# A change to a kernel

A Trainium2 kernel in Tile. Each change is traced through the code before it is run; then its result is given, and at the end why.

## The inputs

From the reference program:

~~~python
D_MODEL = 1024
BATCH = 1
SEQ = 2048
DEPTH = 1
DEC_BATCH = 1
DEC_SEQ = 32
PAST_LEN = 1024
CHUNK = 64
BAND_CHUNKS = 8
ATT_WINDOW = BAND_CHUNKS * CHUNK
A_HEADS = 8
A_HEAD_DIM = D_MODEL // 16
A_WIDTH = A_HEADS * A_HEAD_DIM
REL_MAX = 128
N_REL = (CHUNK - 1) + REL_MAX + 1
B_HEADS = 8
B_HEAD_DIM = D_MODEL // 16
B_WIDTH = B_HEADS * B_HEAD_DIM
B_QKV = 3 * B_WIDTH
CONV_W = 4
GDN_CHUNK = 64
SPLIT_SIZES = (A_WIDTH, A_WIDTH, A_WIDTH, A_WIDTH, B_QKV, B_WIDTH, B_HEADS, B_HEADS, D_MODEL, D_MODEL)
IN_DIM = 4 * A_WIDTH + B_QKV + B_WIDTH + 2 * B_HEADS + 2 * D_MODEL
ALPHA = (2 * DEPTH) ** 0.25
BETA = (8 * DEPTH) ** -0.25
LN_EPS = 1e-5
NORM_EPS = 1e-6
kernel_name = 'hybrid_chunkband_gdn_streaming_step'
~~~

The reference program's inputs, by name, type and shape:

~~~text
x_prompt: float32 [1, 2048, 1024]
x_sample: float32 [1, 32, 1024]
cache_attn_k: float32 [1, 1, 512, 8, 64]
cache_attn_v: float32 [1, 1, 512, 8, 64]
state_conv: float32 [1, 1, 3, 1536]
state_gdn: float32 [1, 1, 8, 64, 64]
ln0_g: float32 [1024]
ln0_b: float32 [1024]
w_in: float32 [1, 1024, 6160]
rel_bias: float32 [1, 8, 192]
conv_w: float32 [1, 4, 1536]
a_log: float32 [1, 8]
dt_bias: float32 [1, 8]
gdn_norm_w: float32 [1, 64]
w_branch_a: float32 [1, 512, 1024]
w_branch_b: float32 [1, 512, 1024]
w_out: float32 [1, 1024, 1024]
ln_g: float32 [1, 1024]
ln_b: float32 [1, 1024]
~~~

## The kernel

This version passes the check below. Parts that the changes do not touch are left out, as marked.

~~~python
import heapq
import math
from collections import deque
from contextlib import ExitStack
import concourse.bass as bass
import concourse.tile as tile
from concourse import mybir
from concourse._compat import with_exitstack
from concourse.masks import make_identity
F32 = mybir.dt.float32
F32R = mybir.dt.float32r
F16 = mybir.dt.float16
# ... lines 13 to 17 left out
P = 128
D = 1024
KD = D // P
SEQ = 2048
DEC = 32
T = SEQ + DEC
HALF = SEQ // 2
NH = 8
NP = NH // 2
HD = 64
CH = 64
BAND = 512
KEYS = BAND + P
NREL = 192
GCOLS = SEQ + CH
ALPHA = 2.0 ** 0.25
LN_EPS = 1e-5
NORM_EPS = 1e-6
NEG = -1e30
# ... lines 37 to 46 stand in the diff
ORDER += [(NP - 1, 3)]
MARGIN = 1.0
LEAD = 4.0
SPL = 2
XV = 2
BLOCKS = [
    [(0, 512, 0), (512, 512, 512)],
    [(0, 512, 1024), (512, 272, 1536), (784, 272, 1808)],
# ... lines 55 to 59 left out
AB_BLOCKS = [[(0, 512, 0), (512, 512, 0)], [(0, 512, 0), (512, 512, 0), (HALF, DEC, 0)]]
HCOLS = [HALF, HALF + DEC]
# ... lines 62 to 67 left out
        self.flow, self.free, self.queue = flow, [0.0] * n, deque()
# ... lines 69 to 74 left out
    def give(self):
        t = self.flow.cur.clock
        if self.queue:
            s = self.queue.popleft()
            s.clock = max(s.clock, t)
            self.flow.push(s)
        else:
            self.free.append(t)
class Mark:
    def __init__(self, flow):
        self.flow, self.at, self.queue = flow, None, []
# ... lines 86 to 92 left out
        self.at = self.flow.cur.clock
# ... lines 94 to 97 left out
class Queue:
    def __init__(self, flow):
        self.items, self.count = deque(), Gate(flow, 0)
    def put(self, x):
        self.items.append(x)
        self.count.give()
    def get(self):
        yield self.count
        return self.items.popleft()
class Flow:
# ... lines 108 to 113 left out
    def start(self, gen, at=None):
        self.push(Stream(gen, self.cur.clock if at is None else at))
# ... lines 116 to 134 left out
    def spend(self, key, cost):
        s = self.cur
        if key == "PE":
            t = s.clock if s.last == key else s.clock + HOP_PE
# ... lines 139 to 156 left out
        self.flow, self.eng, self.key, self.table = flow, eng, key, False
# ... lines 158 to 194 left out
def trunk(ctx: ExitStack, tc: tile.TileContext, x_p, x_s, cache_k, cache_v, st_conv, st_gdn,
# ... lines 196 to 199 left out
    flow = Flow()
    V = Engine(flow, nc.vector, "V")
    S = Engine(flow, nc.scalar, "S")
    G = Engine(flow, nc.gpsimd, "G")
    PE = Engine(flow, nc.tensor, "PE")
    nc.scalar.preload_act_table_set("exp_and_others")
    def dma(dst, src, eng=nc.sync):
# ... lines 207 to 270 left out
        S.activation(out=nalog[:], in_=alog[:], func=AF.Exp)
        V.tensor_scalar(out=nalog[:], in0=nalog[:], scalar1=-1.0, scalar2=None, op0=ALU.mult)
        V.tensor_scalar(out=gnw[:], in0=gnw[:], scalar1=0.5, scalar2=None, op0=ALU.mult)
# ... lines 274 to 284 left out
    wpool = front.enter_context(tc.tile_pool(name="wpool", bufs=1, side="right"))
    def rsqrt(out, in_):
        G.tensor_tensor(out=out, in0=in_, in1=mhalf[0:in_.shape[0], 0:in_.shape[1]], op=ALU.pow)
# ... lines 288 to 291 left out
    def build_h(half, xpool, nx):
# ... lines 293 to 297 left out
        tiles = [(n + P - 1) // P for n in sizes]
# ... lines 299 to 301 left out
            hT[half][b] = [hpool.tile([P, KD, w], F32R, tag=f"{x}{b}", name=f"{x}{half}{b}") for x in ("hi", "lo")]
            freed[b].done()
        def one(b, t, rows):
            c0 = t * P
            gt = half * 8 + b * 4 + t
            xt = xpool.tile([P, D], F32, tag="x", bufs=nx, name=f"x{gt}")
# ... lines 308 to 323 left out
            hi, lo = hT[half][b]
            todo = [2, 2, 2]
            def part(q):
# ... lines 327 to 378 left out
    def h_cols(half, c0, n):
        b = 0 if c0 < SPLIT else 1
        hi, lo = hT[half][b]
# ... lines 382 to 384 left out
        def __init__(self, half, src, evac=None, key=None, cols=P, blocks=None):
# ... lines 386 to 388 left out
    NRAW = 2
    raw_gate, w_gate, sig_slots = gate(NRAW), gate(2), gate(2)
    q_raw, q_w = Queue(flow), Queue(flow)
    def fetch(jobs):
        for job in jobs:
            for k0 in range(0, KD, 4):
                yield raw_gate
                raw = wpool.tile([P, 4, P], F32, tag="wraw", bufs=NRAW, name="wraw")
# ... lines 397 to 403 left out
        for c in range(2):
            yield raw_gate
            wr = wpool.tile([P, 4, P], F32, tag="wraw", bufs=NRAW, name="wr")
            wr = wr[:].rearrange("p k n -> p (k n)")
# ... lines 408 to 413 left out
    def divide():
        while True:
            job, k0, raw, t = yield from q_raw.get()
            yield t
            if k0 == 0:
                yield w_gate
                hi = wpool.tile([P, KD, P], F32R, tag="whi", bufs=2, name="whi")
# ... lines 421 to 431 left out
    def multiply():
        while True:
            some, todo = [], [(0, 0)]
            while todo:
                bi, which = todo.pop(0)
                if which == len(some):
                    some.append((yield from q_w.get()))
                    job = some[which][0]
                    if which == 0:
                        todo = [(b, w) for b in range(len(job.blocks)) for w in range(1 + job.two)][1:]
# ... lines 442 to 482 left out
        S.copy(out=hi, in_=wr)
        yield
        eng.tensor_tensor(out=lo, in0=wr, in1=hi.bitcast(F32), op=ALU.subtract)
# ... lines 486 to 488 left out
    def split_w(br, k, c, wr, t, give=None):
        yield claimed[br]
        cs = slice(c * 512, (c + 1) * 512)
        hi, lo = wres[br]
        yield from split(hi[:, k, cs], lo[:, k, cs], wr, give, V if k % 2 else G, t, w_ready[br, k, c])
    def claim_w(br):
        yield h_free[br]
        wres[br] = [hpool.tile([P, NP, D], F32R, tag=f"{x}{br}", name=f"w{x}{br}") for x in ("hi", "lo")]
# ... lines 497 to 517 left out
    def job_gate(half, br, f):
        def evac(bi, c0, n, gcol, ps):
# ... lines 520 to 526 left out
        return Job(half, [(0, w_in[32 + 8 * br + f])], evac)
    rest = [[job_gate(half, br, f) for br in range(2) for f in range(KD)] for half in range(2)]
    def phase_b(half):
        stack = ExitStack()
        bp = stack.enter_context(tc.tile_pool(name=f"bp{half}", bufs=1, reuse_waits="tile"))
        last = half == 1
        nch_all = HALF // CH + last
        done = mark()
        def chunked(ap):
            return ap.rearrange("p (c i) -> p c i", i=CH)
# ... lines 537 to 542 left out
        def diag(name, bufs):
            ts = []
            for i in range(bufs):
                t = bp.tile([P, 8, P], F32, name=f"{name}{i}")
# ... lines 547 to 553 left out
        col = bp.tile([P, 2, NP, nch_all], F32, name="col")
        negc = bp.tile([P, NP, nch_all], F32, name="negc")
# ... lines 556 to 558 left out
        def block(p, b):
# ... lines 560 to 562 left out
            k.prep, k.side = mark(), mark()
# ... lines 564 to 568 left out
            else:
                cs = slice(8 * b, 8 * b + 8)
                k.nch = 8
                k.gcol, k.beta = col[:, 0, p, cs], col[:, 1, p, cs]
                k.negc = negc[:, p, cs]
# ... lines 574 to 578 left out
        if last:
            order.append(sample)
            sample.qk = bp.tile([P, 2, NP * CH], F32, name="qk_s")
            sample.v = bp.tile([P, NP * CH], F32, name="v_s")
            sample.z = bp.tile([P, NP, DEC], F32, name="z_s")
            G.memset(sample.qk[:], 0.0)
            G.memset(sample.v[:], 0.0)
        for n, k in enumerate(order):
            k.n = n
# ... lines 588 to 601 stand in the diff
                G.memset(chunked(reset)[:, :, 0:1], 0.0)
                if n < w:
                    V.memset(t2[:, n:w], 0.0)
                a = ab[0:NH, 0:n]
                be = ab[32:40, 0:n]
                V.tensor_scalar(out=be, in0=be, scalar1=0.5, scalar2=0.5, op0=ALU.mult, op1=ALU.add)
                V.scalar_tensor_tensor(out=t1[:, 0:n], in0=a, scalar=-1.0, in1=a, op0=ALU.mult, op1=ALU.min)
                yield
                S.activation(out=t1[:, 0:n], in_=t1[:, 0:n], func=AF.Exp)
                S.activation(out=t1[:, 0:n], in_=t1[:, 0:n], func=AF.Ln, bias=one_c[0:NH])
                yield
                V.scalar_tensor_tensor(out=t2[:, 0:n], in0=a, scalar=0.0, in1=t1[:, 0:n], op0=ALU.max, op1=ALU.add)
                V.tensor_scalar(out=t2[:, 0:n], in0=t2[:, 0:n], scalar1=nalog[:], scalar2=None, op0=ALU.mult)
                V.tensor_tensor_scan(out=ab[0:NH, 0:w], data0=reset[:, 0:w], data1=t2[:, 0:w], initial=0.0,
                                     op0=ALU.mult, op1=ALU.add)
                tail_slot.give()
                yield
                t = dma(gc_dram[:, half * HALF + c0:half * HALF + c0 + w], ab[0:NH, 0:w])
                nb, cb = w // CH, c0 // CH
                yield bank["b"]
                cps = pt("b")[:, 0:nb * 40].rearrange("p (c r) -> p c r", r=40)
                for c in range(nb):
                    for h in range(2):
                        PE.matmul(cps[HS[h], c, :], ab[0:40, c * CH:(c + 1) * CH], ident[0:40, 0:40],
                                  start=True, stop=True)
                yield
                for qn, r0 in ((0, 0), (1, 32)):
                    for h in range(2):
                        V.tensor_copy(col[HS[h], qn, :, cb:cb + nb],
                                      cps[HS[h], :, r0 + h:r0 + NH:2].rearrange("p c n -> p n c"))
                bank["b"].give()
                yield
                nv = negc[:, :, cb:cb + nb]
                S.activation(out=nv, in_=col[:, 0, :, cb:cb + nb], func=AF.Exp)
# ... lines 636 to 650 stand in the diff
                yield
                V.scalar_tensor_tensor(out=ab[0:NH], in0=ps[0:NH, 0:n], scalar=dtb[:], in1=ab[0:NH], op0=ALU.add,
                                       op1=ALU.add)
                V.tensor_tensor(out=ab[32:40], in0=ps[32:40, 0:n], in1=ab[32:40], op=ALU.add)
                bank["pj"].give()
# ... lines 656 to 663 stand in the diff
            yield
            for t in range(1, 4):
                V.scalar_tensor_tensor(out=acc[:, 0:n], in0=raw[:, t:t + n], scalar=cwT[:, f, t:t + 1],
                                       in1=acc[:, 0:n], op0=ALU.mult, op1=ALU.add)
                yield
            e = bp.tile([P, 512], F32, tag="e", bufs=1, name="e")
            S.activation(out=e[:, 0:n], in_=acc[:, 0:n], func=AF.Tanh, scale=0.5)
# ... lines 671 to 677 stand in the diff
        def job_conv(p, i):
            f = 4 * i + p
            raw = raw_s = None
            def begin():
                nonlocal raw, raw_s
                raw = bp.tile([P, 3 + HALF], F32, tag="raw", bufs=2, name=f"raw{p}{i}")
                G.tensor_copy(raw[:, 0:3], carry[:, f, :])
                if last:
                    raw_s = bp.tile([P, 3 + DEC], F32, tag="raw_s", bufs=2, name=f"raws{p}{i}")
                    G.tensor_copy(raw_s[:, 0:3], carry_s[:, f, :])
            def finish(b):
                k = blocks[p][b]
                if i == 0:
                    yield qk_slots
                    k.qk = bp.tile([P, 2, 512], F32, tag="qk", bufs=NQK, name=f"qk{p}{b}")
                if i == 2:
                    yield v_slots
                    k.v = bp.tile([P, 512], F32, tag="v", bufs=2, name=f"v{p}{b}")
                yield from conv(raw[:, b * 512:b * 512 + 515], f, 512, k.qk[:, i, :] if i < 2 else k.v[:])
                if i:
                    (k.qk_ready if i == 1 else k.v_ready).done()
                if b == 1:
                    G.tensor_copy(carry[:, f, :], raw[:, HALF:HALF + 3])
                    if last:
                        G.tensor_copy(carry_s[:, f, :], raw_s[:, DEC:DEC + 3])
                        cs = slice(p * CH, p * CH + DEC)
                        yield from conv(raw_s, f, DEC, sample.qk[:, i, cs] if i < 2 else sample.v[:, cs])
                        if p == NP - 1 and i:
                            (sample.qk_ready if i == 1 else sample.v_ready).done()
                    raw_slots.give()
            def evac(bi, c0, n, gcol, ps):
                if bi == 0:
                    begin()
                m = min(n, HALF - c0)
                S.copy(out=raw[:, 3 + c0:3 + c0 + m], in_=ps[:, 0:m])
                if m < n:
                    S.copy(out=raw_s[:, 3:3 + DEC], in_=ps[:, m:n])
                bank["pj"].give()
                yield
                if bi == 0:
                    todo.put(lambda: finish(0))
                elif bi == len(BLOCKS[half]) - 1:
                    todo.put(lambda: finish(1))
            return evac, (raw_slots,)
        def job_z(p):
            def evac(bi, c0, n, gcol, ps):
                m = min(n, HALF - c0)
# ... lines 725 to 728 left out
                V.scalar_tensor_tensor(out=t[:, 0:m], in0=t[:, 0:m], scalar=1.0, in1=ps[:, 0:m],
                                       op0=ALU.add, op1=ALU.mult)
                if m < n:
                    V.scalar_tensor_tensor(out=sample.z[:, p, :], in0=t[:, m:n], scalar=1.0, in1=ps[:, m:n],
                                           op0=ALU.add, op1=ALU.mult)
# ... lines 734 to 737 left out
                if bi == 0:
                    blocks[p][0].z_ready.done()
                elif bi == len(BLOCKS[half]) - 1:
# ... lines 741 to 743 left out
            return evac, ()
        def prep():
            yield decay_done
            for k in order:
                yield e_slot
                nch = k.nch
                n = nch * CH
                gcb = k.gcb = bp.tile([P, 512], F32, tag="gcb", bufs=1, name="gcb")
                g0 = half * HALF
                for h in range(2):
                    if k.p is None:
                        src = gc_dram[:].rearrange("(p h) t -> h p t", h=2)[h:h + 1, :, SEQ:SEQ + CH]
                        t = dma(chunked(gcb[HS[h], 0:n]), src.to_broadcast([HD, NP, CH]))
                    else:
                        c0 = g0 + k.b * 512
                        t = dma(gcb[HS[h], 0:n], gc_dram[2 * k.p + h:2 * k.p + h + 1, c0:c0 + n].to_broadcast([HD, n]))
                yield t
                e_in = k.e_in = bp.tile([P, 8, HD], F32, tag="e_in", bufs=1, name="e_in")
                V.tensor_tensor(out=e_in[:, 0:nch], in0=chunked(gcb[:, 0:n]), in1=bcast(k.gcol, nch), op=ALU.subtract)
                yield
                for h in range(2):
                    G.affine_select(out=hv(e_in, h)[:, 0:nch], in_=hv(e_in, h)[:, 0:nch],
                                    pattern=[[0, nch], [1, HD]], base=0, channel_multiplier=-1,
                                    compare_op=ALU.is_ge, fill=NEG)
                yield
                S.activation(out=e_in[:, 0:nch], in_=e_in[:, 0:nch], func=AF.Exp)
                yield
                k.sc = bp.tile([P, 4, 8], F32, tag="sc", bufs=5, name="sc")
                s_k, s_l = (k.sc[:, i, 0:nch] for i in (2, 3))
                V.tensor_tensor(out=s_k, in0=chunked(gcb[:, 0:n])[:, :, CH - 1], in1=k.gcol, op=ALU.subtract)
                ex = k.ex = bp.tile([P, 512], F32, tag="ex", bufs=1, name="ex")
                S.activation(out=ex[:, 0:n], in_=gcb[:, 0:n], func=AF.Exp)
                S.activation(out=s_k, in_=s_k, func=AF.Exp)
                yield
                V.tensor_copy(s_l, chunked(ex[:, 0:n])[:, :, CH - 1])
                k.prep.done()
# ... lines 780 to 850 left out
        def local():
            for k in order:
                yield from system(k)
        def system(k):
# ... lines 855 to 862 left out
            qk, e_in, sc = k.qk, k.e_in, k.sc
# ... lines 864 to 900 left out
        def solve():
            while True:
                k, t = yield from q_sys.get()
                sys_p = bp.tile([P, 32, 32], F32, tag="sys_p", bufs=1, name="sys_p")
                sys_u = bp.tile([P, 8, 32], F32, tag="sys_u", bufs=1, name="sys_u")
                sys_t = bp.tile([P, 8, 32], F32, tag="sys_t", bufs=1, name="sys_t")
                G.memset(sys_u[:], 0.0)
                for g in range(4):
                    G.memset(sys_u[g * 32:(g + 1) * 32].rearrange("p r i -> p (r i)")[:, g::36], 1.0)
                yield t
                p0 = pd[k.n % 2][:]
                yield dma(sys_p[:].rearrange("p j i -> p (j i)"),
                          bass.AP(p0.tensor, p0.offset, [[0, 4], [1024, 32], [1, 1024]]))
                yield from substitute(sys_p, sys_u, sys_t)
                for g in range(4):
                    t = dma(ud[k.n % 2][:].rearrange("s (r g i) -> g s r i", g=4, i=32)[g], sys_u[g * 32:(g + 1) * 32])
                flow.start(inverse(k, t))
# ... lines 918 to 976 left out
        def chain():
            for k in order:
                yield k.ready
                sc, v_t = k.sc, k.v_t
                for c in range(k.nch):
                    st = k.state[c]
                    vc = v_t[:, c if k.p is None else c % 4 * 2 + c // 4, :]
                    yield bank["a"]
                    xs = pt("a")
                    PE.matmul(xs[:, 0:HD], k.kb[:, c, :], st, start=True, stop=True)
                    yield bank["a"]
                    os_ = pt("a")
                    PE.matmul(os_[:, 0:HD], k.qb[:, c, :], st, start=True, stop=False)
                    flow.cur.last = None
                    r = bp.tile([P, HD], F32, tag="r", bufs=2, name="r")
                    V.scalar_tensor_tensor(out=r[:], in0=xs[:, 0:HD], scalar=k.negc[:, c:c + 1],
                                           in1=vc, op0=ALU.mult, op1=ALU.add)
                    bank["a"].give()
                    yield bank["a"]
                    ys = pt("a")
                    PE.matmul(ys[:, 0:HD], k.ub[:, c, :], r[:], start=True, stop=True)
                    yield
                    vn = bp.tile([P, HD], F32, tag="vn", bufs=2, name="vn")
                    V.tensor_scalar(out=vn[:], in0=ys[:, 0:HD], scalar1=sc[:, 1, c:c + 1], scalar2=None, op0=ALU.mult)
                    bank["a"].give()
                    yield
                    yield bank["c"]
                    ds_ = pt("c")
                    PE.matmul(ds_[:, 0:HD], k.kdb[:, c, :], vn[:], start=True, stop=True)
                    PE.matmul(os_[:, 0:HD], k.qkb[:, c, :], vn[:], start=False, stop=True)
                    V.scalar_tensor_tensor(out=st, in0=st, scalar=sc[:, 3, c:c + 1], in1=ds_[:, 0:HD],
                                           op0=ALU.mult, op1=ALU.add)
                    bank["c"].give()
                    S.copy(out=vc, in_=os_[:, 0:HD])
                    bank["a"].give()
                    yield
                for g in (par_slots, side_slots, u_slots):
                    g.give()
                flow.start(tail(k))
        def tail(k):
            nch = k.nch
            n = nch * CH
            yield tail_slot
            sq = bp.tile([P, 512], F32, tag="po", bufs=1, name="sqo")
            S.activation(out=chunked(sq[:, 0:n]), in_=k.v_t[:, 0:nch], func=AF.Square)
            yield
            ms = bp.tile([P, 3, 8], F32, tag="ms", bufs=2, name="ms")
            m0, m1, m2 = (ms[:, i, 0:nch] for i in range(3))
            V.tensor_reduce(out=m0, in_=chunked(sq[:, 0:n]), axis=AX.X, op=ALU.add)
# ... lines 1026 to 1029 left out
            m1 = ms[:, 1, 0:nch]
# ... lines 1031 to 1033 left out
            V.tensor_scalar(out=m0, in0=m0, scalar1=1.0 / HD, scalar2=NORM_EPS, op0=ALU.mult, op1=ALU.add)
            yield
            rsqrt(m2, m0)
            yield
            V.tensor_tensor(out=m2, in0=m2, in1=m1, op=ALU.mult)
            yield
            G.tensor_tensor(out=k.v_t[:, 0:nch], in0=k.v_t[:, 0:nch], in1=bcast(m2, nch), op=ALU.mult)
            yield
            yield k.z_ready
            o = half * HALF + (k.b or 0) * 512
            if k.p is None:
                gb = bp.tile([P, NP, DEC], F32, tag="gs", bufs=1, name="gs")
                for h in range(2):
                    yield bank["a"]
                    ps = pt("a")
                    for c in range(nch):
                        PE.matmul(ps[HS[h], c * CH:(c + 1) * CH], k.v_t[HS[h], c, :], ident[HS[h], HS[h]],
# ... lines 1051 to 1055 left out
            else:
                gb = bp.tile([P, 2, 4 * CH], F32, tag="po", bufs=1, name="gb")
                cs = [slice(o + g * CH, o + (g + 4) * CH) for g in (0, 4)]
                for i in range(2):
                    t = dma(gb[HS[i]], z_dram[k.p][:, cs[i]].rearrange("(h e) t -> e h t", h=2))
# ... lines 1061 to 1065 left out
                for h in range(2):
                    zv = chunked(gb[:, h, :])
                    V.scalar_tensor_tensor(out=zv, in0=ps[:].rearrange("p (c h i) -> p h c i", h=2, i=CH)[:, h],
# ... lines 1069 to 1071 left out
                for i in range(2):
                    t = dma(g_dram[1][k.p][:, cs[i]].rearrange("(h e) t -> e h t", h=2), gb[HS[i]])
                yield t
            vt_slots.give()
            if k.p is None:
                yield
                for q in range(NP):
                    dma(g_dram[1][q][:, SEQ:T], gb[:, q, :])
            tail_slot.give()
            if k is order[-1]:
                done.done()
        def make(p, i):
# ... lines 1084 to 1090 stand in the diff
        stack = ExitStack()
        ap = stack.enter_context(tc.tile_pool(name=f"ap{half}", bufs=1, reuse_waits="tile"))
        last = half == 1
        base = BAND if last else 0
        KW = base + HALF
        done = mark()
        vf_slot, vt_slots, kst_slots, q_slots, z_slots = gate(1), gate(2), gate(2), gate(2), gate(1)
# ... lines 1098 to 1109 left out
        def biases():
            for k in pairs:
                k.bias = []
                for h in range(2):
# ... lines 1114 to 1118 left out
                    V.memset(b[0:CH, KEYS - CH:KEYS], NEG)
                    V.memset(b[CH:P, 0:CH], NEG)
                    yield
                    k.b[h].done()
        def rows_out(src, n, dst, p):
            for t in range(0, n, P):
# ... lines 1125 to 1130 left out
                S.copy(out=ro[:m], in_=ps[:m, 0:P])
# ... lines 1132 to 1135 left out
        def job_v(k):
# ... lines 1137 to 1143 left out
            def rest():
                if not last:
                    dma(v_dram[p][:], vf[:, HALF - BAND:HALF])
# ... lines 1147 to 1154 left out
                for t in range(0, KW // P, 4):
# ... lines 1156 to 1163 left out
                    S.copy(out=vt[:, t:t + 4, 0, :], in_=pv)
                    yield
                    V.tensor_tensor(out=vt[:, t:t + 4, 1, :], in0=pv, in1=vt[:, t:t + 4, 0, :], op=ALU.subtract)
# ... lines 1167 to 1169 left out
                if last:
# ... lines 1171 to 1176 left out
                    S.copy(out=k.v_s[:], in_=ps[:DEC, 0:P])
# ... lines 1178 to 1181 left out
            def evac(bi, c0, n, gcol, ps):
# ... lines 1183 to 1190 left out
        def job_k(k):
# ... lines 1192 to 1198 left out
            def evac(bi, c0, n, gcol, ps):
# ... lines 1200 to 1202 left out
                cs = slice(base + c0, base + c0 + m)
# ... lines 1204 to 1231 left out
        def job_q(k):
# ... lines 1233 to 1240 left out
            def evac(bi, c0, n, gcol, ps):
# ... lines 1242 to 1244 left out
                cs = slice(c0, c0 + m)
# ... lines 1246 to 1260 left out
        def job_z(k):
# ... lines 1262 to 1266 left out
            def evac(bi, c0, n, gcol, ps):
# ... lines 1268 to 1280 left out
        def scores(h):
            hr = HS[h]
            for k in pairs:
# ... lines 1284 to 1286 left out
                for t in range(8):
                    gt = half * 8 + t
# ... lines 1289 to 1297 left out
                    parts = [(0, nkc)] if nkc <= 512 else [(0, nkc // 2), (nkc // 2, nkc // 2)]
# ... lines 1299 to 1326 left out
        def values(h):
            hr = HS[h]
            while True:
                k, t, gt, w, sb, nk, kc = yield from q_val[h].get()
# ... lines 1331 to 1400 left out
        def sample(k):
# ... lines 1402 to 1465 left out
            V.scalar_tensor_tensor(out=ga[:], in0=ps[:, 0:DEC], scalar=0.5, in1=k.zs[:, HALF:HALF + DEC],
# ... lines 1467 to 1469 left out
            yield dma(g_dram[0][p][:, SEQ:T], ga[:])
# ... lines 1471 to 1482 left out
    def all_jobs():
        for half in range(2):
            for what in [None] * HEAD[half] + ["ab"] + ORDER:
                if what is None:
                    yield rest[half].pop(0)
                elif what == "ab":
                    yield Job(half, [(0, w_ab[:, :, 0:NH]), (32, w_ab[:, :, NH:2 * NH])], key=(1, None, 0), cols=HD,
# ... lines 1490 to 1493 left out
            for _ in range(TAIL[half]):
# ... lines 1495 to 1522 left out
    with tc.tile_pool(name="x0", bufs=1, reuse_waits="tile") as xp:
# ... lines 1524 to 1530 left out
    for half in range(2):
# ... lines 1532 to 1537 left out
        if half == 0:
            flow.start(build_h(1, ap, 4), flow.cur.clock + AHEAD)
# ... lines 1540 to 1542 left out
            stack.close()
        else:
            for p in range(NP):
                dma(ng_p[2 * p:2 * p + 2].rearrange("h k v -> (h k) v"), state[:, p, :])
                dma(ng_s[2 * p:2 * p + 2].rearrange("h k v -> (h k) v"), state_s[:, p, :])
            flow.start(carries(), flow.cur.clock + 20.0)
            flow.run(done)
            stack.close()
# ... lines 1551 to 1557 stand in the diff
        for _ in range(3):
            yield x_slots
            x_t.append(fp.tile([P, D], F32, tag="xt", bufs=3, name="wr")[:])
        def load(br, c):
            w, tiles = (w_b, m_t[3:] + x_t) if br else (w_a, [None] + m_t)
            cs = slice(c * 512, (c + 1) * 512)
            for k in range(1 - br, NP):
                wr = tiles[k][:, cs]
                t = dma(wr, w[k * P:(k + 1) * P, cs])
                flow.start(split_w(br, k, c, wr, t))
# ... lines 1568 to 1585 left out
    def last_weights():
        yield room
        x_t = []
        for _ in range(3):
            yield x_slots
            x_t.append(fp.tile([P, D], F32, tag="xt", bufs=3, name="wr")[:])
        r_t = [rowv[name][:] for name in ("l0g", "l0b", "lng", "lnb")]
        def load(k, c, half):
            cs = slice(c * 512, (c + 1) * 512)
            t = dma(half, w_out[k * P:(k + 1) * P, cs])
            flow.start(split(wo[0][k][:, cs], wo[1][k][:, cs], half, None, V if k % 2 else G, t, w_ready["o", k, c]))
            yield t - LEAD
        def row(name, src):
            for c in range(2):
                yield w_ready["o", 2 * list(rowv).index(name) + c, 0]
            t = dma(rowv[name][:], src.rearrange("(o d) -> o d", o=1).to_broadcast([P, D]))
            if name[0:2] == "l0":
                flow.start(scale(rowv[name][:], t, name == "l0b"))
# ... lines 1604 to 1609 left out
        for k in range(KD):
            yield from load(k, 0, r_t[k // 2][:, k % 2 * 512:(k % 2 + 1) * 512])
        for k in range(KD):
# ... lines 1613 to 1619 left out
        for k in range(1, KD, 2):
# ... lines 1621 to 1623 left out
        for name, src in (("lng", ln_g), ("lnb", ln_b)):
            yield from row(name, src)
        norm_ready.done()
    rows_ready, norm_ready, room, b_sent = (mark() for _ in range(4))
    g_sent = [mark(), mark()]
    FB = 256
    NB = SEQ // FB
    FW = FB + DEC
    all_done = mark()
# ... lines 1633 to 1639 stand in the diff
        m[0][p].done()
        yield
        (V if p % SPL else G).tensor_tensor(out=glo[:, p, 0:n], in0=glo[:, p, 0:n].bitcast(F32), in1=ghi[:, p, 0:n].bitcast(F32),
                        op=ALU.subtract)
        m[1][p].done()
    def load_g():
        for b in range(NB):
            c0 = b * FB
            n = FB if b < NB - 1 else FW
            yield g_slot
            for br in range(2):
                if b == 0 and br:
                    yield b_sent
                ghi = fp.tile([P, NP, FW], F32R, tag=f"ghi{br}", bufs=1, name="ghi")
                glo = fp.tile([P, NP, FW], F32R, tag=f"glo{br}", bufs=1, name="glo")
# ... lines 1655 to 1660 left out
                q_g[br].put((ghi, glo, m))
                yield
    def order(b):
        todo = [(f, br) for f in range(KD) for br in range(2)]
        if b == 0:
            todo.sort(key=lambda w: w[0] if w[0] >= SGB else w[1] - 2)
        return todo
    def merge():
        for b in range(NB):
            c0, n = b * FB, FB if b < NB - 1 else FW
            gs = [None, None]
            mh = ml = None
            m_here = mark()
            m_ready = [[mark() for _ in range(KD)] for _ in range(2)]
            def fold(f, parts, n=n, m_ready=m_ready):
# ... lines 1676 to 1694 stand in the diff
            for f, br in order(b):
                    fs = slice(f * P, (f + 1) * P)
                    parts, both = all_parts[f], all_both[f]
                    sg, t = yield from q_sg.get()
                    parts.append(sg)
                    yield bank["a"]
                    ps = pt("a")
                    if f == 0:
                        gs[br] = yield from q_g[br].get()
# ... lines 1704 to 1715 left out
                    def evac(f=f, sg=sg, ps=ps, t=t, parts=parts, both=both):
                        yield t
                        V.scalar_tensor_tensor(out=sg[:, 0:n], in0=sg[:, 0:n], scalar=1.0, in1=ps[:, 0:n],
                                               op0=ALU.add, op1=ALU.mult)
                        bank["a"].give()
                        yield
                        both[0] += 1
                        if both[0] == 2:
# ... lines 1724 to 1734 stand in the diff
                    name = ("pj", "b")[c]
                    yield bank[name]
# ... lines 1737 to 1752 stand in the diff
            n = FB if b < NB - 1 else FW
            for f, br in order(b):
                    yield sg_slots[br]
                    sg = fp.tile([P, FW], F32, tag=f"sg{br}", bufs=SGB, name="sg")
                    t = dma(sg[:, 0:n], sig_dram[br][f][:, b * FB:b * FB + n])
                    q_sg.put((sg, t))
                    if b == 0:
                        yield t - LEAD
# ... lines 1761 to 1771 stand in the diff
        w.st = fp.tile([P, 2, 6], F32, tag="fst", bufs=3, name="fst")
        yield dma(xt[:rows], x_s if rows < P else x_p[gt * P:(gt + 1) * P, :])
        yield rows_ready
        V.tensor_scalar(out=xt[:rows], in0=xt[:rows], scalar1=mv[:rows, gt, 0:1],
                        scalar2=mv[:rows, gt, 1:2], op0=ALU.subtract, op1=ALU.mult)
        yield
        eng = V if gt < XV else G
        eng.tensor_tensor(out=xt[:rows], in0=xt[:rows], in1=rowv["l0g"][:rows], op=ALU.mult)
        yield
        eng.tensor_tensor(out=xt[:rows], in0=xt[:rows], in1=rowv["l0b"][:rows], op=ALU.add)
        w.ready.done()
    def finish(w, gt, rows, c, ps, end):
# ... lines 1784 to 1791 stand in the diff
        yield
        if c == 0:
            w.half_done.done()
            return
        yield w.half_done
        m2 = fp.tile([P, 2], F32, tag="m2", bufs=2, name="m2")
        V.bn_aggr(out=m2[:rows], in_=w.st[:rows])
        V.tensor_scalar(out=m2[:rows, 1:2], in0=m2[:rows, 1:2], scalar1=LN_EPS, scalar2=None, op0=ALU.add)
# ... lines 1800 to 1812 stand in the diff
        if end:
            all_done.done()
    fp = ctx.enter_context(tc.tile_pool(name="fp", bufs=1, reuse_waits="tile"))
    wo = [[fp.tile([P, D], F32R, name=f"wo{x}{k}") for k in range(KD if x == "h" else KD - 2)] for x in "hl"]
    flow.start(weights())
    flow.start(merge())
# ... lines 1819 to 1824 stand in the diff
        rowv[name] = fr.tile([P, D], F32, name=name)
    room.done()
    flow.run(all_done)
def kernel(**inputs):
    import numpy as np
    import concourse.bacc as _bacc
    import concourse.tile as _tile
# ... lines 1832 to 1836 left out
    arrays = {
        "x_p": a["x_prompt"][0], "x_s": a["x_sample"][0],
        "cache_k": a["cache_attn_k"].reshape(BAND, 512), "cache_v": a["cache_attn_v"].reshape(BAND, 512),
        "st_conv": a["state_conv"].reshape(3, 1536), "st_gdn": a["state_gdn"].reshape(NH, HD, HD),
        "ln0_g": a["ln0_g"], "ln0_b": a["ln0_b"],
        "w_in": w[:, cols].reshape(KD, P, 48, P).transpose(2, 1, 0, 3),
        "w_ab": w[:, 4096:4112].reshape(KD, P, 16).transpose(1, 0, 2),
# ... lines 1844 to 1848 left out
    outs = [("y_p", (SEQ, D)), ("y_s", (DEC, D)), ("nk_p", (BAND, 512)), ("nv_p", (BAND, 512)),
            ("nc_p", (3, 1536)), ("ng_p", (NH, HD, HD)), ("nk_s", (DEC, 512)), ("nv_s", (DEC, 512)),
            ("nc_s", (3, 1536)), ("ng_s", (NH, HD, HD))]
# ... lines 1852 to 1858 left out
    shapes = [(1, SEQ, D), (1, DEC, D), (1, 1, BAND, NH, HD), (1, 1, BAND, NH, HD), (1, 1, 3, 1536),
              (1, 1, NH, HD, HD), (1, 1, DEC, NH, HD), (1, 1, DEC, NH, HD), (1, 1, 3, 1536), (1, 1, NH, HD, HD)]
    return tuple(r["out_" + k].reshape(s) for (k, _), s in zip(outs, shapes))
~~~

## The check

Each version is built for the chip and then run in the instruction-level simulator with its race detector on. The run must end, and the outputs must be finite and agree with the reference within bounds. A version can fail by a data race, a semaphore race, a deadlock, NaN or inf, wrong values, a read of memory that it has not written, or a refusal by the build. The simulator fills memory that was never written with NaN and refuses most reads of bytes that still belong to an earlier tile. Tile gives a tile its slot at its first write; tiles of one tag take their slots in the order in which the code first writes them, while other ready work may be reordered; a deadlock over slots is found when the kernel is built.

## Change 1, to the kernel above

~~~diff
--- before.py
+++ after.py
@@ -37,10 +37,10 @@
 PLN = 14.0 * math.log(2.0)
 VTOP = 1024.0
 NQK = 4
-HEAD, TAIL = [2, 2], [6, 6]
-AHEAD = 120.0
-HOP_PE, HOP, HOP_SAME = 0.15, 0.2, 0.12
-FILL = [1, 1, 2, 1]
+HEAD, TAIL = [3, 2], [5, 6]
+AHEAD = 140.0
+HOP_PE, HOP, HOP_SAME = 0.12, 0.2, 0.12
+FILL = [1, 2, 2, 1]
 ORDER = [(0, 0), (0, 1), (0, 2), None]
 for _p in range(1, NP):
     ORDER += [(_p, 0), (_p, 1), (_p, 2), (_p - 1, 3)] + [None] * FILL[_p]
@@ -588,14 +588,14 @@
         raw_slots, qk_slots, v_slots = gate(2), gate(NQK), gate(2)
         par_slots, side_slots, u_slots = gate(3), gate(2), gate(2)
         e_slot, tail_slot, p_slots, vt_slots = gate(1), gate(1), gate(2), gate(2)
-        todo, q_sys = Queue(flow), Queue(flow)
+        todo, decays, q_sys = Queue(flow), Queue(flow), Queue(flow)
         def job_ab():
             raw = raw_s = None
             def decay(bi, c0, n):
                 w = max(n, CH)
                 ab = raw[:, c0:c0 + w] if bi < 2 else raw_s[:, 0:w]
-                t1 = bp.tile([P, 512], F32, tag="acc", bufs=1, name="row1")[0:NH]
-                t2 = bp.tile([P, 512], F32, tag="e", bufs=1, name="row2")[0:NH]
+                t1 = bp.tile([P, 512], F32, tag="ex", bufs=1, name="row1")[0:NH]
+                t2 = bp.tile([P, 8, HD], F32, tag="e_in", bufs=1, name="row2")[0:NH].rearrange("p c i -> p (c i)")
                 yield tail_slot
                 reset = bp.tile([P, 512], F32, tag="po", bufs=1, name="reset")[0:NH]
                 G.memset(reset, 1.0)
@@ -636,15 +636,14 @@
                 V.tensor_scalar(out=nv, in0=nv, scalar1=-1.0, scalar2=None, op0=ALU.mult)
                 if bi == len(AB_BLOCKS[half]) - 1:
                     yield t
-                    raw_slots.give()
                     decay_done.done()
             def evac(bi, c0, n, gcol, ps):
                 nonlocal raw, raw_s
                 if bi == 0:
-                    raw = bp.tile([P, 3 + HALF], F32, tag="raw", bufs=2, name="ab")
+                    raw = bp.tile([P, 32, 32], F32, tag="sys_p", bufs=1, name="ab")[:].rearrange("p j i -> p (j i)")
                     G.memset(raw[0:40, 0:HALF], 0.0)
                     if last:
-                        raw_s = bp.tile([P, CH], F32, tag="raw_s", bufs=2, name="ab_s")
+                        raw_s = bp.tile([P, CH], F32, name="ab_s")
                         V.memset(raw_s[:], 0.0)
                 ab = raw[:, c0:c0 + n] if bi < 2 else raw_s[:, 0:n]
                 S.copy(out=ab[0:40], in_=ps[HD:HD + 40, 0:n])
@@ -656,8 +655,8 @@
                 yield
                 S.activation(out=ab[32:40], in_=ab[32:40], func=AF.Tanh, scale=0.5)
                 yield
-                todo.put(lambda: decay(bi, c0, n))
-            return evac, (raw_slots,)
+                decays.put(lambda: decay(bi, c0, n))
+            return evac, ()
         def conv(raw, f, n, out):
             acc = bp.tile([P, 512], F32, tag="acc", bufs=1, name="acc")
             S.activation(out=acc[:, 0:n], in_=raw[:, 0:n], func=AF.Copy, scale=cwT[:, f, 0:1])
@@ -671,7 +670,7 @@
             yield
             V.scalar_tensor_tensor(out=out, in0=e[:, 0:n], scalar=1.0, in1=acc[:, 0:n], op0=ALU.add, op1=ALU.mult)
             yield
-        def worker():
+        def worker(todo):
             while True:
                 f = yield from todo.get()
                 yield from f()
@@ -1084,7 +1083,7 @@
             if p is None:
                 return job_ab()
             return job_conv(p, i) if i < 3 else job_z(p)
-        for g in (worker(), prep(), local(), solve(), chain()):
+        for g in (worker(todo), worker(decays), prep(), local(), solve(), chain()):
             flow.start(g)
         return stack, make, done
     def phase_a(half):
@@ -1551,7 +1550,7 @@
     def weights():
         m_t = []
         for tag in ("mh", "ml"):
-            t = fp.tile([P, KD, FW], F32, tag=tag, bufs=1, name="wr")
+            t = fp.tile([P, KD, FB], F32, tag=tag, bufs=1, name="wr")
             t = t[:].rearrange("p k n -> p (k n)")
             m_t += [t[:, i * D:(i + 1) * D] for i in range(2)]
         x_t = []
@@ -1633,7 +1632,7 @@
     g_slot, m_slot, x_slots = gate(1), gate(0), gate(3)
     SGB = 3
     sg_slots = [gate(SGB), gate(SGB)]
-    q_g, q_x, q_sg = [Queue(flow), Queue(flow)], Queue(flow), Queue(flow)
+    q_g, q_x, q_sg = [Queue(flow), Queue(flow)], [Queue(flow), Queue(flow)], Queue(flow)
     def split_g(ghi, glo, p, m, n, t):
         yield t
         S.copy(out=ghi[:, p, 0:n], in_=glo[:, p, 0:n].bitcast(F32))
@@ -1676,19 +1675,23 @@
                 nonlocal mh, ml
                 if f == 0:
                     yield m_slot
-                    mh = fp.tile([P, KD, FW], F32R, tag="mh", bufs=1, name="mh")
-                    ml = fp.tile([P, KD, FW], F32R, tag="ml", bufs=1, name="ml")
+                    mh = fp.tile([P, KD, FB], F32R, tag="mh", bufs=1, name="mh")
+                    ml = fp.tile([P, KD, FB], F32R, tag="ml", bufs=1, name="ml")
                     m_here.done()
                 yield m_here
                 V.tensor_tensor(out=parts[0][:, 0:n], in0=parts[0][:, 0:n], in1=parts[1][:, 0:n], op=ALU.add)
                 yield
                 sg_slots[1].give()
-                hi = mh[:, f, 0:n]
-                S.copy(out=hi, in_=parts[0][:, 0:n])
+                eng = G if f % 2 else V
+                S.copy(out=mh[:, f], in_=parts[0][:, 0:FB])
                 m_ready[0][f].done()
                 yield
-                (G if f % 2 else V).tensor_tensor(out=ml[:, f, 0:n], in0=parts[0][:, 0:n], in1=hi.bitcast(F32),
-                                                  op=ALU.subtract)
+                eng.tensor_tensor(out=ml[:, f], in0=parts[0][:, 0:FB], in1=mh[:, f].bitcast(F32), op=ALU.subtract)
+                if n > FB:
+                    S.copy(out=ms[:, f, 0:DEC], in_=parts[0][:, FB:n])
+                    yield
+                    eng.tensor_tensor(out=ms[:, f, DEC:], in0=parts[0][:, FB:n], in1=ms[:, f, 0:DEC].bitcast(F32),
+                                      op=ALU.subtract)
                 sg_slots[0].give()
                 m_ready[1][f].done()
             all_parts, all_both = [[] for _ in range(KD)], [[0] for _ in range(KD)]
@@ -1724,11 +1727,10 @@
                             yield from fold(f, parts)
                     flow.start(evac())
             g_slot.give()
-            nt = (n + P - 1) // P
-            for t in range(nt):
-                rows = min(P, n - t * P)
+            for t in (2, 0, 1) if n > FB else (0, 1):
+                rows = P if t < 2 else DEC
                 gt = b * 2 + t
-                w = yield from q_x.get()
+                w = yield from q_x[t // 2].get()
                 ts_ = slice(t * P, t * P + rows)
                 for c in range(2):
                     cs = slice(c * 512, (c + 1) * 512)
@@ -1737,16 +1739,19 @@
                     ps = pt(name)
                     for k in range(KD):
                         yield w_ready["o", k, c]
-                        yield m_ready[0][k]
-                        PE.matmul(ps[:rows], mh[:, k, ts_], wo[0][k][:, cs], start=(k == 0), stop=False)
+                        yield m_ready[t // 2][k]
+                        x, m = (mh[:, k, ts_], P) if t < 2 else (ms[:, k], 2 * DEC)
+                        PE.matmul(ps[:m], x, wo[0][k][:, cs], start=(k == 0), stop=False)
                         yield
-                        PE.matmul(ps[:rows], mh[:, k, ts_], wo[1][k][:, cs], start=False, stop=False)
+                        PE.matmul(ps[:m], x, wo[1][k][:, cs], start=False, stop=(m < P and k == KD - 1))
                         yield
                     for k in range(KD):
+                        if m < P:
+                            break
                         yield m_ready[1][k]
-                        PE.matmul(ps[:rows], ml[:, k, ts_], wo[0][k][:, cs], start=False, stop=(k == KD - 1))
+                        PE.matmul(ps[:m], ml[:, k, ts_], wo[0][k][:, cs], start=False, stop=(k == KD - 1))
                         yield
-                    flow.start(finish(w, gt, rows, c, ps, b == NB - 1 and t == nt - 1))
+                    flow.start(finish(w, gt, rows, c, ps, b == NB - 1 and t == 1))
             m_slot.give()
     def sg_ahead():
         for b in range(NB):
@@ -1761,11 +1766,12 @@
     class Rows:
         pass
     def x_ahead():
-        for gt in range(SEQ // P + 1):
+        n = SEQ // P
+        for gt in [*range(n - 2), n, n - 2, n - 1]:
             yield x_slots
             w = Rows()
             flow.start(x_load(w, gt, P if gt < SEQ // P else DEC))
-            q_x.put(w)
+            q_x[gt == SEQ // P].put(w)
     def x_load(w, gt, rows):
         w.ready, w.half_done = mark(), mark()
         w.xt = xt = fp.tile([P, D], F32, tag="xt", bufs=3, name="xt")
@@ -1784,8 +1790,10 @@
         cs = slice(c * 512, (c + 1) * 512)
         yield w.ready
         xt = w.xt
-        V.scalar_tensor_tensor(out=xt[:rows, cs], in0=ps[:rows], scalar=0.5, in1=xt[:rows, cs],
-                               op0=ALU.mult, op1=ALU.add)
+        parts = [ps[:rows], ps[rows:2 * rows]] if rows < P else [ps[:rows]]
+        for part in parts:
+            V.scalar_tensor_tensor(out=xt[:rows, cs], in0=part, scalar=0.5, in1=xt[:rows, cs],
+                                   op0=ALU.mult, op1=ALU.add)
         bank[("pj", "b")[c]].give()
         yield
         V.bn_stats(out=w.st[:rows, c, :], in_=xt[:rows, cs])
@@ -1800,13 +1808,12 @@
         yield
         rsqrt(m2[:rows, 1:2], m2[:rows, 1:2])
         yield
-        V.tensor_scalar(out=xt[:rows], in0=xt[:rows], scalar1=m2[:rows, 0:1], scalar2=m2[:rows, 1:2],
-                        op0=ALU.subtract, op1=ALU.mult)
+        yield norm_ready
+        V.scalar_tensor_tensor(out=xt[:rows], in0=xt[:rows], scalar=m2[:rows, 0:1], in1=rowv["lng"][:rows],
+                               op0=ALU.subtract, op1=ALU.mult)
         yield
-        yield norm_ready
-        V.tensor_tensor(out=xt[:rows], in0=xt[:rows], in1=rowv["lng"][:rows], op=ALU.mult)
-        yield
-        V.tensor_tensor(out=xt[:rows], in0=xt[:rows], in1=rowv["lnb"][:rows], op=ALU.add)
+        V.scalar_tensor_tensor(out=xt[:rows], in0=xt[:rows], scalar=m2[:rows, 1:2], in1=rowv["lnb"][:rows],
+                               op0=ALU.mult, op1=ALU.add)
         yield
         yield dma(y_s if rows < P else y_p[gt * P:(gt + 1) * P, :], xt[:rows])
         x_slots.give()
@@ -1819,6 +1826,7 @@
     flow.run(front_done)
     front.close()
     fr = ctx.enter_context(tc.tile_pool(name="fr", bufs=1, side="right", reuse_waits="tile"))
+    ms = fr.tile([P, KD, 2 * DEC], F32R, name="ms")
     wo[1] += [fr.tile([P, D], F32R, name=f"wol{k}") for k in range(KD - 2, KD)]
     rowv = {}
     for name in ("l0g", "l0b", "lng", "lnb"):
~~~

### Trace

1. The diff, hunk by hunk:
   - Constants: `HEAD`, `TAIL`, `AHEAD`, `HOP_PE` and `FILL`, meaning job order and modelled clocks.
   - Phase b: a new queue `decays`. `t1` and `t2` move to tags `ex` and `e_in`. The ab `raw` moves to tag `sys_p`, `raw_s` gets its own tile, and ab no longer takes `raw_slots`. `worker` takes its queue as an argument.
   - `weights`: the `mh`/`ml` staging tiles shrink from FW to FB columns.
   - `q_x` becomes two queues.
   - `fold`: `mh`/`ml` hold 256 columns, and the 32 sample rows go to a new `ms`.
   - `merge`: order (2, 0, 1) in the last block, and 64-row matmuls for t=2.
   - `x_ahead`: new order. `finish`: two PSUM parts and a fused layer norm. `fr`: new tile `ms`.

2. Job counts. The `None` entries in `ORDER` were 1 + (1+2+1) = 5 and become 1 + (2+2+1) = 6. With head and tail, half 0 goes from 2+5+6 = 13 to 3+6+5 = 14, and half 1 from 13 to 2+6+6 = 14. `rest[half]` holds 2·8 = 16. Do the pops overrun? The printed pops do not. Who yields the other 3 (now 2) is in left-out lines after the `ORDER` loop, so this stays a small open point. `AHEAD` and `HOP_PE` only alter the modelled time at which streams emit, and gates and marks still govern emission.

3. ab buffer size. `[P, 32, 32]` rearranged is 1024 columns, and HALF = 1024. `raw[0:40, 0:HALF]` is memset in full. Blocks 0:512 and 512:1024 fit, and the third block (half 1, n=32) uses `raw_s[:, 0:64]`, which is zeroed first. The former 3 extra columns were never indexed by `decay`.

4. Can `solve` take the one `sys_p` slot while ab still lives? `solve` writes it after `q_sys.get()`, fed from `system(k)`, which needs the `k.e_in` that `prep` makes. `prep` begins with `yield decay_done`. `decay_done.done()` comes in the last `decay`, after its matmuls on `ab` and the `gc_dram` transfer. The queue is served by one worker, so earlier blocks finished too. The ab tile is the first writer of the tag and its readers are all emitted before the second. No slot cycle arises.

5. Tags `ex` and `e_in`. `prep` is their other printed user, again after `decay_done`. Within decays, blocks 0, 1 and 2 run one after another. `t2` is 8·64 = 512 columns after the rearrange, so `t2[:, 0:w]` with w ≤ 512 fits. For n=32, w=64, `V.memset(t2[:, n:w])` fills 32:64 before the scan. `t1` is written to n before its reads.

6. Two workers now interleave. What do they share? `conv` uses `acc` and `e`, which decay no longer touches. Decay takes `tail_slot` for `po` and gives it after the scan that reads `reset`. It also takes `bank["b"]` and gives it after the copies. Conv waits on neither; its `qk_slots` and `v_slots` are not held by decay. Separating them removes a dependency of decay on conv slots.

7. `raw_slots`. The give in decay and the tuple in the return of `job_ab` are removed together. Conv jobs keep the pair (take on job, give in `finish` at b=1). Balanced. `ab_s` is a separate named tile of 256 bytes in phase b of half 1; the whole total cannot be formed from the printed lines.

8. `weights` staging. `KD*FB` = 2048 = 2·D columns, so the slices 0:1024 and 1024:2048 fit exactly. Four tiles still come out, and `m_t[3:] + x_t` still has four entries.

9. Space for `ms`: 8·64·4 = 2048 bytes in `fr`. `mh` and `ml` each lose 8·32·4 = 1024 bytes in `fp`, so the sum is unchanged and the total at the end does not grow.

10. `fold`, blocks 0..6: n=256. `mh[:, f]` and `ml[:, f]` take 256 columns from `parts[0][:, 0:FB]`. Block 7: n=288, and columns 256:288 go to `ms[:, f, 0:32]` as rounded hi and `ms[:, f, 32:64]` as lo. Is `ms` bound at that time? It is created after `flow.run(front_done)`. Block 7 needs `m_slot` after seven merge blocks, and each waits on `w_ready["o", k, c]`, whose loads begin after `room`. So it exists. `tail`'s `ms` is a separate local name.

11. `ms` reads. For t=2 the wait is `m_ready[t // 2][k]` = `m_ready[1][k]`, done after both `ms` writes. For t=0,1 hi waits `m_ready[0]` and lo waits `m_ready[1]`. Every `ms` byte for that k is written before the matmul. G touches only SBUF here.

12. The t=2 matmul: the stationary operand is 64 columns, the output `ps[:64]` by 512 fp32, one bank. Start is at k=0 with `wo[0]`, stop at k=7 with `wo[1]`, 16 matmuls covering the same rows. The ml loop breaks. Rows 0:32 hold hi·(wh+wl), rows 32:64 hold lo·(wh+wl). Their sum has one tiny extra lo·wl product, closer to exact.

13. `finish` for rows=32: parts `ps[:32]` and `ps[32:64]`, each times 0.5, added to `xt[:32]`. Does the second start in another quadrant illegally? The Trainium skill page "VectorE: DVE Perf Modes" restricts two SBUF inputs in different quadrants; here one input is PSUM and one is SBUF. The bank is given after both reads. The two updates of `xt` are a dependency that Tile tracks.

14. Queues. `x_ahead` sends 0..13, 16, 14, 15. `q_x[True]` receives only 16; `q_x[False]` receives 0..15 in order. Merge at b=7 asks 16, then 14, 15. With three `xt` slots, 13, 16, 14 can be live, and each finishes without needing a later one. `gt` = 14+2 = 16 matches `mv`.

15. End of run: `all_done` now follows gt 15. Could gt 16 still be unemitted? Its matmuls and evacuation come before those of two 128-row tiles, and its tail is the same chain of steps, so in the modelled clock it leads by two tiles.

16. Layer norm: (x−mean)·g, then ·rstd + b, equals the earlier formula. `norm_ready` is waited for before `lng`, and `lnb` follows it. The scalars `m2` are written before use, with `rsqrt` before the second operation.

17. Weighing. The riskiest new access is PE's read of `ms[:, k]`, closed by `m_ready[1][k]` after both writes; next is the shared `sys_p` slot, closed by `decay_done`. The left-out pops of `rest` and the 256 bytes in phase b remain as residue. The forecast is a pass.

Verdict before the run: it passes the check (chance of passing: 84 in 100).

### Result

The version passed the check.

## Why change 1 passed

A near version deadlocked:

~~~text
DeadlockException: Deadlock detected!
Tile raws01_10325 (needed by I-10326, InstTensorCopy from kernel.py::189) is waiting for a slot of tag 'raw_s' of pool 'bp1' (bufs=2); all of that tag's slots are held by ab_s_10054, raws00_10155.
If the tiles on a line above must be live at the same time, raise bufs= for their tag or give some of them another tag.
  line 1855, in kernel: with _tile.TileContext(nc) as tc:
~~~

From that version to this one (the hunks that bear on the fault; 11 others are left out):

~~~diff
--- before.py
+++ after.py
@@ -644,5 +644,5 @@
                     G.memset(raw[0:40, 0:HALF], 0.0)
                     if last:
-                        raw_s = bp.tile([P, CH], F32, tag="raw_s", bufs=2, name="ab_s")
+                        raw_s = bp.tile([P, CH], F32, name="ab_s")
                         V.memset(raw_s[:], 0.0)
                 ab = raw[:, c0:c0 + n] if bi < 2 else raw_s[:, 0:n]
~~~

The riskiest place is the lifetime of `raw_s` in the ab job of half 1. This change stops `job_ab` from taking `raw_slots`, so `gate(2)` now admits two conv jobs while ab is still live. Each conv job creates a tile of tag `raw_s`, `bufs=2`. The passing version gives ab its own slot with `raw_s = bp.tile([P, CH], F32, name="ab_s")`, so the tag serves only the two jobs that the gate counts.

The near version kept `tag="raw_s", bufs=2` for `ab_s`. Its message names exactly this: `raws01_10325`, needed by the tensor copy I-10326, waits while `ab_s_10054` and `raws00_10155` hold both slots. Three live tiles meet two slots. The copy fits `G.tensor_copy(raw_s[:, 0:3], carry_s[:, f, :])` in `begin`. Likely it stands on Pool's queue ahead of work that the last `decay` needs, such as `G.memset(reset, 1.0)`, so `ab_s` is never released; the message does not name that other side.

In the original kernel the ab job shared the tag too, but returned `(raw_slots,)` and called `raw_slots.give()` only at the end of the last decay, so at most two holders existed. The deciding rule, that a tag has `bufs` slots and live tiles beyond them wait, comes from the message.

The trace in hindsight. The forecast was right. Step 7 comes nearest to the decision: it pairs the removed give with the removed gate and notes that `ab_s` is a separate tile, but treats it as a question of 256 bytes and never counts the holders of tag `raw_s`. Step 4 closes the parallel risk for `sys_p` through `decay_done`. Step 2 rests partly on left-out lines, step 4 on the unprinted put to `q_sys`, and step 15 on an estimate of modelled clocks. The pass settles the open pops of `rest`, the space in phase b, and the end at `all_done` for this build and simulator; it settles nothing about the chip.

To carry over. When a job stops taking the gate that counted its tiles, recount for every tag it still uses how many tiles can be live against `bufs`, including small side tiles such as `ab_s`.
